# A change to a kernel

A Trainium2 kernel in Tile. Each change is traced through the code before it is run; then its result is given, and at the end why.

## The inputs

From the reference program:

~~~python
D_MODEL = 1024
BATCH = 1
SEQ = 512
DEPTH = 2
CHUNK = 64
QBLOCK = 128
HEAD_DIM = 64
HEADS_A = 8
HEADS_B = 8
WIDTH_A = HEADS_A * HEAD_DIM
WIDTH_B = HEADS_B * HEAD_DIM
D_MIX = WIDTH_A + WIDTH_B
IDX_HEADS = 8
IDX_DIM = 64
TOPK_MAX = 256
N_BUCKETS = 32
MAX_DISTANCE = 128
ALPHA = (2.0 * DEPTH) ** 0.25
DN_BETA = (8.0 * DEPTH) ** -0.25
LN_EPS = 1e-5
SPLIT_SIZES = (WIDTH_A, WIDTH_A, WIDTH_A, WIDTH_A,
               WIDTH_B, WIDTH_B, WIDTH_B, WIDTH_B,
               IDX_HEADS * IDX_DIM, IDX_DIM, IDX_HEADS)
N_IN = int(sum(SPLIT_SIZES))
SPLIT_POINTS = tuple(int(v) for v in np.cumsum(SPLIT_SIZES)[:-1])
V_COLS = ((2 * WIDTH_A, 3 * WIDTH_A), (4 * WIDTH_A + 2 * WIDTH_B, 4 * WIDTH_A + 3 * WIDTH_B))
kernel_name = "hybrid_stickbreak_dsa_deepnorm"
_drawn_inputs = setup_inputs
def setup_inputs(seed: int = 0) -> dict:
    key = jax.random.key(seed)
    k_x, k_in, k_out, k_g, k_b, k_rb = jax.random.split(key, 6)
    x = jax.random.normal(k_x, (BATCH, SEQ, D_MODEL), jnp.float32)
    col_scale = np.ones((N_IN,), np.float32)
    for lo, hi in V_COLS:
        col_scale[lo:hi] = DN_BETA
    w_in = (jax.random.normal(k_in, (DEPTH, D_MODEL, N_IN), jnp.float32)
            * (D_MODEL ** -0.5) * jnp.asarray(col_scale))
    w_out = jax.random.normal(k_out, (DEPTH, D_MIX, D_MODEL), jnp.float32) * (D_MIX ** -0.5) * DN_BETA
    ln_g = 1.0 + 0.02 * jax.random.normal(k_g, (DEPTH, D_MODEL), jnp.float32)
    ln_b = 0.02 * jax.random.normal(k_b, (DEPTH, D_MODEL), jnp.float32)
    rel_bias = 0.5 * jax.random.normal(k_rb, (N_BUCKETS, HEADS_B), jnp.float32)
    return {"x": x, "w_in": w_in, "w_out": w_out, "ln_g": ln_g, "ln_b": ln_b,
            "rel_bias": rel_bias}
def setup_inputs(seed=0):
    import zlib
    import numpy as np
    out = dict(_drawn_inputs(seed))
    spreads = {}
    factors = {'rel_bias': 6.778}
    for name, (base, spread) in spreads.items():
        noise = np.random.default_rng([zlib.crc32(name.encode()), seed]).standard_normal(out[name].shape)
        drawn = base * np.exp(spread * noise) if base else spread * noise
        out[name] = __import__('jax').numpy.asarray(drawn.astype(out[name].dtype))
    for name, factor in factors.items():
        out[name] = (out[name] * factor).astype(out[name].dtype)
    return out
~~~

## The kernel

This version passes the check below.

~~~python
import math
from contextlib import ExitStack
import numpy as np
import concourse.bass as bass
import concourse.tile as tile
from concourse import mybir
from concourse._compat import with_exitstack
from concourse.masks import make_identity
F32 = mybir.dt.float32
F32R = mybir.dt.float32r
BF16 = mybir.dt.bfloat16
AF = mybir.ActivationFunctionType
ALU = mybir.AluOpType
P = 128
D = 1024
S = 512
DEPTH = 2
KC = D // P
NTB = S // P
HD = 64
W256 = 256
TOPK = 128
IDX_HEADS = 8
N_BUCKETS = 32
MAX_DISTANCE = 128
ALPHA = (2.0 * DEPTH) ** 0.25
LN_EPS = 1e-5
SCALE = 1.0 / math.sqrt(HD)
NREL = 640
MASKED = -1.0e30
INADMISSIBLE = -1.0e38
TAKEN = -3.0e38
COL = {
    "A": {"q": 0, "k": 512, "v": 1024, "g": 1536},
    "B": {"q": 2048, "k": 2560, "v": 3072, "g": 3584},
}
GROUPS = [("A", 0), ("A", 1), ("B", 0), ("B", 1)]
def fills(l):
    f = [("I", 1, "q", 11), ("A", 0, "k", 17), ("A", 0, "q", 23)]
    f += [("A", 0, "v", 27), ("A", 1, "g", 30), ("B", 0, "g", 33)] if l == 0 else [("A", 1, "g", 28), ("B", 0, "g", 32)]
    f += [("A", 1, "k", 36), ("A", 1, "q", 39), ("A", 1, "v", 43), ("A", 0, "g", 47), ("B", 1, "g", 49), ("B", 0, "k", 52), ("B", 0, "q", 55)]
    f += [("B", 0, "v", 61), ("B", 1, "k", 66), ("B", 1, "q", 70), ("B", 1, "v", 77)]
    return [(u[:3], u[3]) for u in f]
UNITS = [("I", 0, "q")] + [u for u, _ in fills(0)]
SLOTS = 24 + 64
WEIGHT = (1.0, 1.0, 1.0, 1.0)
FRAC = (0.25, 0.5)
GATE_EXP = 8
P1 = (78, 82, 86, 90)
SPLITS = (76, 78, 81, 85)
SPLIT6 = 84
PREP = (77, 86)
RATE = 1.65
def unit_col(u):
    kind, i, c = u
    return (4096 if kind == "I" else COL[kind][c]) + i * W256
def t5_bucket(rel):
    half = N_BUCKETS // 2
    max_exact = half // 2
    ret = np.where(rel > 0, half, 0)
    n = np.abs(rel)
    edges = [8, 12, 16, 23, 32, 46, 64, 91]
    large = max_exact - 1 + sum((n >= e).astype(np.int64) for e in edges)
    return ret + np.where(n < max_exact, n, large)
@with_exitstack
def tile_hybrid(ctx: ExitStack, tc: tile.TileContext, xt, x, w_in, w_ki, w_out, ln_g, ln_b, rel_bias, onehot, out, depth=DEPTH):
    nc = tc.nc
    V, A, G, T = nc.vector, nc.scalar, nc.gpsimd, nc.tensor
    const = ctx.enter_context(tc.tile_pool(name="const", bufs=1))
    big = ctx.enter_context(tc.tile_pool(name="big", bufs=1))
    wp = ctx.enter_context(tc.tile_pool(name="wp", bufs=4))
    qp = ctx.enter_context(tc.tile_pool(name="qp", bufs=3))
    kp = ctx.enter_context(tc.tile_pool(name="kp", bufs=3))
    vp = ctx.enter_context(tc.tile_pool(name="vp", bufs=2))
    gp = ctx.enter_context(tc.tile_pool(name="gp", bufs=3))
    wk = ctx.enter_context(tc.tile_pool(name="wk", bufs=3))
    tp = ctx.enter_context(tc.tile_pool(name="tp", bufs=2))
    sm = ctx.enter_context(tc.tile_pool(name="sm", bufs=4))
    PS = bass.MemoryType.PSUM
    ppj = ctx.enter_context(tc.tile_pool(name="ppj", bufs=3, space=PS))
    pz = ctx.enter_context(tc.tile_pool(name="pz", bufs=2, space=PS))
    ptr = ctx.enter_context(tc.tile_pool(name="ptr", bufs=2, space=PS))
    po = ctx.enter_context(tc.tile_pool(name="po", bufs=1, space=PS))
    dp = ctx.enter_context(tc.tile_pool(name="dp", bufs=1, space=bass.MemoryType.DRAM))
    ctx.enter_context(tc.manual_schedule(engines={mybir.EngineType.PE, mybir.EngineType.Activation, mybir.EngineType.DVE, mybir.EngineType.Pool}))
    XH = big.tile([P, NTB, KC, P], F32R, name="XH")
    XL = big.tile([P, NTB, KC, P], F32R, name="XL")
    XN = big.tile([P, NTB, D], F32, name="XN")
    M = big.tile([P, 8, S], F32, name="M")
    AT = [[big.tile([P, 13 * P], F32R, name=f"AT{i}{j}") for j in range(2)] for i in range(2)]
    OM = [big.tile([P, S + 1], F32, name=f"OM{i}") for i in range(2)]
    mask = [const.tile([P, P * (b + 1)], BF16, name=f"mask{b}") for b in range(NTB)]
    ident = const.tile([P, P], F32, name="ident")
    identb = const.tile([P, P], BF16, name="identb")
    mhalf = const.tile([P, 1], F32, name="mhalf")
    f_dram = dp.tile([8, NREL], F32, name="f_dram")
    def at_block(t, sb, q0, nq):
        o = sb * 384 + q0 * P
        return t[:, o : o + nq * P]
    def constants():
        make_identity(nc, ident)
        V.tensor_copy(identb, ident)
        V.memset(mask[0], 0.0)
        V.memset(mask[0][0:64, 64:P], MASKED)
        V.memset(mhalf, -0.5)
        for t in OM:
            V.memset(t[:, S : S + 1], 1.0)
        for i in range(2):
            for j in range(2):
                V.memset(at_block(AT[i][j], 3, 2, 1).bitcast(F32), 0.0)
    def split(hi, lo, src, lo_engine=V):
        A.activation(hi, src, AF.Copy)
        lo_engine.tensor_tensor(lo, src, hi, ALU.subtract)
    def twin(dst, src):
        nc.sync.dma_start(dst.bitcast(F32), src.bitcast(F32))
    class Stream:
        def __init__(self, specs):
            self.specs, self.raw, self.done = specs, {}, {}
            self.loaded = self.ready = self.want = 0
        def load(self, upto, pieces=1):
            while self.loaded <= min(upto, self.ready + 1, len(self.specs) - 1):
                i = self.loaded
                src, n = self.specs[i]
                raw = wp.tile([P, 1024], F32, tag="raw", name=f"raw{i}", bufs=2)
                for j in range(pieces):
                    c = slice(j * n // pieces, (j + 1) * n // pieces)
                    nc.sync.dma_start(raw[:, c], src[:, c])
                self.raw[i] = raw
                self.loaded += 1
        def prep(self, upto, lo_engine=G):
            while self.ready <= min(upto, len(self.specs) - 1):
                i = self.ready
                n = self.specs[i][1]
                self.load(i)
                raw = self.raw.pop(i)
                hi = wp.tile([P, 1024], F32R, tag="whi", name=f"whi{i}")
                lo = wp.tile([P, 1024], F32R, tag="wlo", name=f"wlo{i}")
                A.activation(hi[:, :n], raw[:, :n], AF.Copy)
                for c in (slice(0, n // 2), slice(n // 2, n)):
                    lo_engine.tensor_tensor(lo[:, c], raw[:, c], hi[:, c], ALU.subtract)
                self.done[i] = (hi, lo)
                self.ready += 1
                self.load(i + 2)
        def get(self, i, ahead=2):
            self.prep(i)
            self.want = i + ahead
            return self.done[i]
        def prep_ahead(self):
            self.prep(self.want)
    def units(l):
        u = [u for u, _ in fills(l)]
        return ["ki", ("I", 0, "q")] + u if l == 0 else [("A", 0, "v"), "ki", ("I", 0, "q")] + u
    specs, index = [], {}
    for l in range(depth):
        for unit in units(l):
            index[l, unit] = len(specs)
            if unit == "ki":
                specs.append((w_ki[l], 8 * 72))
            else:
                specs += [(w_in[l, UNITS.index(unit), c], 1024) for c in range(2)]
        index[l, "o"] = len(specs)
        specs += [(w_out[l, half, mt], 1024) for half in range(2) for mt in range(4)]
    stream = Stream(specs)
    later = []
    def flush():
        while later:
            later.pop(0)()
    def run(gen):
        for _ in gen:
            flush()
            stream.prep_ahead()
        flush()
    def mm3(o, w, kc, first, last):
        o = o.rearrange("p (a b) -> p a b", b=P)
        T.matmul(o, w[0], XH[:, :, kc, :], start=first, stop=False)
        T.matmul(o, w[0], XL[:, :, kc, :], start=False, stop=False)
        T.matmul(o, w[1], XH[:, :, kc, :], start=False, stop=last)
    def project_t(l, unit, evac):
        n = 72 if unit == "ki" else P
        for c in range(1 if unit == "ki" else 2):
            w = stream.get(index[l, unit] + c)
            acc = ppj.tile([P, S], F32, tag="pj", name="pj")[:n]
            for kc in range(KC):
                mm3(acc, [t[:, kc * n : (kc + 1) * n] for t in w], kc, kc == 0, kc == KC - 1)
                if kc == KC - 1:
                    later.append(lambda c=c, acc=acc: evac(c, acc))
                yield 648
    def project_v(l, unit, vt):
        i = index[l, unit]
        stream.prep(i + 1)
        w = [stream.done[i + h] for h in range(2)]
        vv = vt.rearrange("p t (a r) -> p t a r", r=256)
        for tb in range(NTB):
            if tb:
                stream.want = i + min(tb + 1, 3)
            acc = ppj.tile([P, S], F32, tag="pj", name="pjv")[:, :W256]
            for kc in range(KC):
                whi, wlo = (t[:, (kc % 4) * W256 : (kc % 4 + 1) * W256] for t in w[kc // 4])
                T.matmul(acc, XH[:, tb, kc, :], whi, start=kc == 0, stop=False)
                T.matmul(acc, XL[:, tb, kc, :], whi, start=False, stop=False)
                T.matmul(acc, XH[:, tb, kc, :], wlo, start=False, stop=kc == KC - 1)
                if kc == KC - 1:
                    later.append(lambda tb=tb, acc=acc: evac_v(vv, tb, acc))
                yield 324
    def evac_v(vv, tb, p):
        src = p.rearrange("p (a r d) -> p a r d", r=2, d=HD)
        hi = [vv[:, tb, :, 192 * r : 192 * r + HD] for r in range(2)]
        for r in range(2):
            A.activation(hi[r], src[:, :, r, :], AF.Copy)
        for r in range(2):
            V.tensor_tensor(vv[:, tb, :, HD + HD * r : 2 * HD + HD * r], src[:, :, r, :], hi[r], ALU.subtract)
    def evac_q(tiles, c, p):
        q = qp.tile([P, 2, S], F32R, tag="q", name="q")
        tiles[c] = q
        A.activation(q[0:64, 0, :], p[0:64], AF.Copy)
        A.activation(q[64:128, 1, :], p[64:128], AF.Copy)
        V.tensor_tensor(q[64:128, 0, :], p[0:64], q[0:64, 0, :], ALU.subtract)
        V.tensor_tensor(q[0:64, 1, :], p[64:128], q[64:128, 1, :], ALU.subtract)
    def evac_k(tiles, c, p):
        k = kp.tile([P, 4, S], F32R, tag="k", name="k")
        tiles[c] = k
        A.activation(k[0:64, 0, :], p[0:64], AF.Copy)
        A.activation(k[64:128, 2, :], p[64:128], AF.Copy)
        V.tensor_tensor(k[0:64, 1, :], p[0:64], k[0:64, 0, :], ALU.subtract)
        V.tensor_tensor(k[64:128, 3, :], p[64:128], k[64:128, 2, :], ALU.subtract)
        twin(k[64:128, 0:2, :], k[0:64, 0:2, :])
        twin(k[0:64, 2:4, :], k[64:128, 2:4, :])
    def load_x(kc, n):
        raw = XN.rearrange("p a b -> p (a b)")[:, kc * S : (kc + n) * S]
        nc.sync.dma_start(raw, xt[:, kc * S : (kc + n) * S])
    def split_x(kc):
        src = XN.rearrange("p a b -> p (a b)")[:, kc * S : (kc + 1) * S].rearrange("p (a b) -> p a b", b=P)
        split(XH[:, :, kc, :], XL[:, :, kc, :], src)
    def first_units(evac_ki, evac_qi):
        done = []
        raws = kp.tile([P, 4, S], F32, tag="k", name="raws").rearrange("p a b -> p (a b)")
        raws = [vp.tile([P, NTB, 4 * P], F32, tag="v", name="raw0").rearrange("p a b -> p (a b)"), raws[:, :1024], raws[:, 1024:]]
        for i in range(3):
            done.append(tuple(wp.tile([P, 1024], F32R, tag=tag, name=f"{tag}{i}") for tag in ("whi", "wlo")))
        bias["oh"] = kp.tile([P, 4, S], F32, tag="k", name="oh").rearrange("p a b -> p (a b)")
        accs = [ppj.tile([P, S], F32, tag="pj", name="pj") for _ in range(2)]
        warm = tp.tile([P, S], F32, tag="t", name="warm").bitcast(BF16)
        V.memset(warm[:, :S], 0.0)
        idle = po.tile([P, S], F32, tag="o", name="idle")
        for _ in range(9):
            T.matmul(idle, warm[:, :P], warm[:, :S], start=True, stop=True)
        accs.append(po.tile([P, S], F32, tag="o", name="pjo"))
        cuts = [0, 1, 2, 4, 6, 8]
        for a, b in zip(cuts, cuts[1:]):
            load_x(a, b - a)
            for i in range(3):
                n = specs[i][1] // 8
                nc.sync.dma_start(raws[i][:, a * n : b * n], specs[i][0][:, a * n : b * n])
        stream.loaded = stream.ready = 3
        stream.load(4)
        for a, b in zip(cuts, cuts[1:]):
            for kc in range(a, b):
                split_x(kc)
                if kc == a:
                    for i in range(3):
                        n = specs[i][1] // 8
                        c = slice(a * n, b * n)
                        split(done[i][0][:, c], done[i][1][:, c], raws[i][:, c], lo_engine=G)
                for i in range(3):
                    n = specs[i][1] // 8
                    mm3(accs[i][:n], [t[:, kc * n : (kc + 1) * n] for t in done[i]], kc, kc == 0, kc == KC - 1)
            if a == 0:
                constants()
            if b == 6:
                stream.prep(3, V)
        for i in range(3):
            stream.done[i] = done[i]
        evac_ki(0, accs[0][:72])
        for c in range(2):
            evac_qi(c, accs[c + 1])
        stream.prep(4)
    bias = {}
    def load_bias_table():
        oh = bias["oh"]
        nc.sync.dma_start(oh[:N_BUCKETS, :NREL], onehot)
        nc.sync.dma_start(oh[:N_BUCKETS, NREL : NREL + 8], rel_bias)
    def make_bias_table(second):
        oh = bias["oh"]
        f_sb = oh[:8, 1024 : 1024 + NREL]
        c = slice(512, NREL) if second else slice(0, 512)
        n = c.stop - c.start
        pf = po.tile([P, S], F32, tag="o", name="pf")
        T.matmul(pf[:8, :n], oh[:N_BUCKETS, NREL : NREL + 8], oh[:N_BUCKETS, c], start=True, stop=True)
        A.activation(f_sb[:, c], pf[:8, :n], AF.Copy, scale=1.0 / SCALE)
        if second:
            nc.sync.dma_start(f_dram, f_sb)
    def load_residual():
        for tb in range(NTB):
            nc.sync.dma_start(XN[:, tb], x[tb * P : (tb + 1) * P, :])
    def qk(q, slot, k, ks, qb, n):
        lhs = q[:, slot, qb * P : (qb + 1) * P]
        return (lhs, k[:, ks, :n]), (lhs, k[:, ks + 1, :n])
    class Block:
        def __init__(self, qb):
            self.qb, self.n = qb, P * (qb + 1)
        def product(self, q, slot, k, ks, mask=None, cols=None, spare=False):
            nn = max(self.n, 256)
            self.z = ptr.tile([P, S], F32, tag="tr", name="z") if spare else pz.tile([P, S], F32, tag="z", name="z")
            (a, b), (c, d) = qk(q, slot, k, ks, self.qb, nn)
            T.matmul(self.z[:, :nn], a, b, start=True, stop=False)
            if mask is not None:
                T.matmul(self.z[:, cols], identb, mask, start=False, stop=False, skip_group_check=True)
            T.matmul(self.z[:, :nn], c, d, start=False, stop=True)
        def transpose(self):
            self.tr = ptr.tile([P, S], F32, tag="tr", name="tr")
            for sb in range(self.qb + 1):
                T.transpose(self.tr[:, sb * P : (sb + 1) * P], self.p[:, sb * P : (sb + 1) * P], ident)
        def blocks(self, t):
            b = t[:, self.qb * P : self.qb * P + P]
            return bass.AP(tensor=b.tensor, offset=b.offset, ap=[list(b.ap[0]), [384, self.qb + 1], [1, P]])
        def evacuate(self, at):
            self.src = self.tr[:, : self.n].rearrange("p (s c) -> p s c", c=P)
            A.activation(self.blocks(at[0]), self.src, AF.Copy)
        def evacuate_lo(self, at):
            V.tensor_tensor(self.blocks(at[1]), self.src, self.blocks(at[0]), ALU.subtract)
    turn = {"om": 0, "at": 0}
    def layer(l):
        last_layer = l == depth - 1
        st = {}
        QKV = {}
        absw = sm.tile([P, NTB, 8], F32, tag="absw", name="absw", bufs=1)
        sgn = sm.tile([P, NTB, 8], F32, tag="sgn", name="sgn", bufs=1)
        scores = [None]
        made = set()
        def evac_ki(c, p):
            st["ki"] = ki = kp.tile([P, 4, S], F32R, tag="k", name="ki")
            st["wt"] = tp.tile([P, S], F32, tag="t", name="wt")
            V.tensor_copy(st["wt"][64:72], p[64:72])
            A.activation(ki[0:64, 0, :], p[0:64], AF.Copy)
            V.tensor_tensor(ki[0:64, 1, :], p[0:64], ki[0:64, 0, :], ALU.subtract)
            twin(ki[64:128, 0:2, :], ki[0:64, 0:2, :])
        def head_weights():
            wt = st.pop("wt")
            tw = ptr.tile([P, S], F32, tag="tr", name="tw")
            for tb in range(NTB):
                T.transpose(tw[:, tb * 8 : (tb + 1) * 8], wt[64:72, tb * P : (tb + 1) * P], ident[64:72, 64:72])
            tv = tw[:, : NTB * 8].rearrange("p (a b) -> p a b", b=8)
            V.tensor_scalar(sgn, tv, 0.0, 2.0, ALU.is_ge, ALU.mult)
            V.tensor_scalar(sgn, sgn, -1.0, None, ALU.add)
            V.tensor_tensor(absw, tv, sgn, ALU.mult)
        def gate(pair, p):
            s = tp.tile([P, S], F32, tag="t", name="sig")
            if pair < GATE_EXP:
                A.activation(s, p, AF.Sigmoid)
            else:
                A.activation(s, p, AF.Exp, scale=-1.0)
                V.tensor_scalar(s, s, 1.0, None, ALU.add)
                V.reciprocal(s, s)
            mixed = [("o", pair, h) in made for h in range(2)]
            rows = [slice(0, P)] if mixed[0] == mixed[1] else [slice(0, HD), slice(HD, P)]
            for r, m in zip(rows, mixed):
                if m:
                    V.tensor_tensor(s[r], p[r], s[r], ALU.mult)
                    G.tensor_tensor(M[r, pair, :], M[r, pair, :], s[r], ALU.mult)
                else:
                    V.tensor_tensor(M[r, pair, :], p[r], s[r], ALU.mult)
            made.add(("g", pair))
        def mix(pair, s, o, engine=G):
            hi, lo = (slice(0, 64), slice(64, 128)) if s == 0 else (slice(64, 128), slice(0, 64))
            t = tp.tile([P, S], F32, tag="t", name="mixt")
            A.activation(t[hi], o[lo], AF.Copy)
            if ("g", pair) in made:
                V.tensor_tensor(t[hi], o[hi], t[hi], ALU.add)
                engine.tensor_tensor(M[hi, pair, :], M[hi, pair, :], t[hi], ALU.mult)
            else:
                V.tensor_tensor(M[hi, pair, :], o[hi], t[hi], ALU.add)
            made.add(("o", pair, s))
        def mix_split(pairs, tbs, lo_engine=G):
            src = M[:, pairs, tbs.start * P : tbs.stop * P].rearrange("p m (a b) -> p m a b", b=P)
            hi, lo = (t[:, tbs, pairs, :].rearrange("p a m b -> p m a b") for t in (XH, XL))
            split(hi, lo, src, lo_engine=lo_engine)
        def project(unit):
            kind, i, c = unit
            g = (kind, i)
            if c == "v":
                QKV[unit] = vp.tile([P, NTB, 4 * P], F32R, tag="v", name="vt")
                return project_v(l, unit, QKV[unit])
            if c == "g":
                return project_t(l, unit, lambda j, p: gate(2 * GROUPS.index(g) + j, p))
            QKV[unit] = [None, None]
            evac = evac_q if c == "q" else evac_k
            return project_t(l, unit, lambda j, p: evac(QKV[unit], j, p))
        class Index(Block):
            def __init__(self, h, qb):
                super().__init__(qb)
                self.h = h
            def stage0(self):
                q = QKV["I", self.h // 4, "q"][self.h % 4 // 2]
                self.product(q, self.h % 2, st["ki"], 0, spare=(3 * self.h + self.qb) % 2 == 0)
            def stage1(self):
                self.r = wk.tile([P, S], F32, tag="w", name="relu")
                A.activation(self.r[:, : self.n], self.z[:, : self.n], AF.Relu, scale=absw[:, self.qb, self.h : self.h + 1])
            def stage2(self):
                qb, h, n = self.qb, self.h, self.n
                if h == 0:
                    if qb == 1:
                        for b in range(1, NTB):
                            scores.append(gp.tile([P, S], F32, tag="g", name=f"scores{b}")[:, : P * (b + 1)])
                    V.tensor_scalar(scores[qb], self.r[:, :n], sgn[:, qb, h : h + 1], None, ALU.mult)
                else:
                    V.scalar_tensor_tensor(scores[qb], self.r[:, :n], sgn[:, qb, h : h + 1], scores[qb], op0=ALU.mult, op1=ALU.add)
                if h == IDX_HEADS - 1:
                    V.memset(scores[qb][0:64, n - 64 : n], INADMISSIBLE)
        class Head:
            def __init__(self, kind, i, hh):
                self.kind, self.i, self.hh = kind, i, hh
                self.pair, self.s = 2 * GROUPS.index((kind, i)) + hh // 2, hh % 2
                self.at = AT[turn["at"] % 2]
                turn["at"] += 1
            def operands(self):
                q, k = (QKV[self.kind, self.i, c][self.hh // 2] for c in "qk")
                return q, self.s, k, 2 * self.s
            def load(self):
                h = 4 * self.i + self.hh
                self.g = gp.tile([P, S], F32, tag="g", name="gbias")
                base = f_dram[h : h + 1, 0:S]
                nc.sync.dma_start(self.g, bass.AP(tensor=base.tensor, offset=base.offset, ap=[[1, P], [1, S]]))
                self.mn, self.sums, self.rec = (sm.tile([P, NTB], F32, tag=t, name=t) for t in ("mn", "sums", "rec"))
            def values(self):
                vt = QKV[self.kind, self.i, "v"]
                self.o = po.tile([P, S], F32, tag="o", name="o")
                for n, (sb, q0, j) in enumerate((sb, q0, j) for sb, q0 in ((0, 0), (1, 1), (2, 2), (3, 2)) for j in range(2)):
                    T.matmul(self.o[:, q0 * P :], vt[:, sb, self.hh * P : (self.hh + 1) * P], at_block(self.at[j], sb, q0, NTB - q0), start=n == 0, stop=n == 7)
        class Stick(Block):
            def __init__(self, head, qb):
                super().__init__(qb)
                self.head = head
            def stage0(self):
                self.product(*self.head.operands())
            def stage1(self):
                n = self.n
                self.om = OM[turn["om"] % 2]
                turn["om"] += 1
                self.p = wk.tile([P, S], F32, tag="w", name="be")
                A.activation(self.om[:, S - n : S], self.z[:, :n], AF.Sigmoid, scale=-SCALE)
                A.activation(self.p[:, :n], self.z[:, :n], AF.Sigmoid, scale=SCALE)
                for t, fill in ((self.om[:, S - P : S], 1.0), (self.p[:, n - P : n], 0.0)):
                    G.affine_select(out=t, in_=t, compare_op=ALU.is_gt, fill=fill, base=0, pattern=[[-1, P]], channel_multiplier=1)
            def stage2(self):
                n = self.n
                rev = self.om[:, S - n : S][:, ::-1]
                V.tensor_tensor_scan(rev, rev, rev, 1.0, ALU.mult, ALU.min)
                V.tensor_tensor(self.p[:, :n], self.p[:, :n], self.om[:, S + 1 - n : S + 1], ALU.mult)
        class Soft(Block):
            def __init__(self, head, qb):
                super().__init__(qb)
                self.head = head
            def stage0(self):
                if self.qb == 0:
                    self.head.load()
                self.product(*self.head.operands(), mask=mask[self.qb], cols=slice(0, self.n))
            def stage1(self):
                h, n, b = self.head, self.n, slice(self.qb, self.qb + 1)
                self.p = wk.tile([P, S], F32, tag="w", name="p")
                p = self.p[:, :n]
                V.tensor_tensor_reduce(out=p, in0=self.z[:, :n], in1=h.g[:, :n][:, ::-1], scale=-SCALE, scalar=3.0e38, op0=ALU.add, op1=ALU.min, accum_out=h.mn[:, b])
            def stage1b(self):
                h, b = self.head, slice(self.qb, self.qb + 1)
                p = self.p[:, : self.n]
                A.activation(p, p, AF.Exp, bias=h.mn[:, b], scale=-1.0, accum_out=h.sums[:, b])
            def stage2(self):
                h, b = self.head, slice(self.qb, self.qb + 1)
                p = self.p[:, : self.n]
                V.reciprocal(h.rec[:, b], h.sums[:, b])
                V.tensor_scalar(p, p, h.rec[:, b], None, ALU.mult)
        tasks = [Index(h, qb) for h in range(IDX_HEADS) for qb in range(1, NTB)]
        for kind, i in GROUPS:
            for hh in range(4):
                head = Head(kind, i, hh)
                tasks += [(Stick if kind == "A" else Soft)(head, qb) for qb in range(NTB)]
        def p1(tb, mts=range(3)):
            def add(acc):
                r = residual(tb, 0)
                V.scalar_tensor_tensor(r, r, ALPHA, acc, op0=ALU.mult, op1=ALU.add)
            return out_project(0, mts, tb, add)
        def residual(tb, half):
            return XN[:, tb, half * S : (half + 1) * S]
        def out_project(half, mts, tb, evac):
            acc = ppj.tile([P, S], F32, tag="pj", name="pjo")
            n = 0
            for mt in mts:
                w = stream.done[index[l, "o"] + 4 * half + mt]
                for j in range(2):
                    m = 2 * mt + j
                    whi, wlo = (t[:, j * S : (j + 1) * S] for t in w)
                    T.matmul(acc, XH[:, tb, m, :], whi, start=n == 0, stop=False)
                    T.matmul(acc, XL[:, tb, m, :], whi, start=False, stop=False)
                    n += 1
                    T.matmul(acc, XH[:, tb, m, :], wlo, start=False, stop=n == 2 * len(mts))
                    if n == 2 * len(mts):
                        later.append(lambda: evac(acc))
                    yield 648
        queue, total = [], 0
        pins = [(0, 7 * 648)]
        for unit, by in fills(l):
            total += 16 * 648
            queue.append(lambda unit=unit: project(unit))
            pins.append((by, total))
        pins.append((P1[0], total))
        for tb, by in enumerate(P1[1:]):
            total += 6 * 648
            queue.append(lambda tb=tb: p1(tb))
            pins.append((by, total))
        def warp(s):
            if s < 24:
                return s
            a = int(s) // 4 * 4
            f = s - a
            return a + sum(w * min(1.0, max(0.0, f - i)) for i, w in enumerate(WEIGHT))
        def target(s):
            s = warp(s)
            for (a, ca), (b, cb) in zip(pins, pins[1:]):
                if s <= b:
                    return ca + (cb - ca) * max(0.0, (s - a) / max(b - a, 1e-9))
            return total
        st["done"] = 0
        st["gen"] = None
        def fill(s):
            while st["done"] < target(s) - 300:
                if st["gen"] is None:
                    if not queue:
                        return
                    st["gen"] = queue.pop(0)()
                step = next(st["gen"], None)
                if step is None:
                    st["gen"] = None
                else:
                    st["done"] += step
        rounds = [qb for _ in range(TOPK // 8) for qb in range(1, NTB)]
        def topk_rounds(s):
            n = 48 - len(rounds)
            for _ in range(min(int(RATE * (warp(s + 1) - 25)) - n, len(rounds))):
                qb = rounds.pop(0)
                m8 = sm.tile([P, 8], F32, tag=f"m8{qb}", name="m8", bufs=2)
                V.max(m8, scores[qb])
                V.match_replace(scores[qb], m8, scores[qb], TAKEN)
                if not rounds:
                    for b in range(1, NTB):
                        V.tensor_scalar(mask[b], scores[b], -2.0e38, MASKED, ALU.is_gt, ALU.mult)
        if l:
            QKV["A", 0, "v"] = nxt["v"]
        qi = [None, None]
        QKV["I", 0, "q"] = qi
        if l == 0:
            first_units(evac_ki, lambda c, p: evac_q(qi, c, p))
        else:
            run(project_t(l, "ki", evac_ki))
            run(project(("I", 0, "q")))
        fill(0)
        head_weights()
        def at(t):
            return tasks[t] if 0 <= t < len(tasks) else None
        for s in range(SLOTS + 3):
            done, old = at(s - 3), at(s - 2)
            done = done if isinstance(done, (Stick, Soft)) and done.qb == NTB - 1 else None
            old = old if isinstance(old, (Stick, Soft)) else None
            if at(s):
                tasks[s].stage0()
            if at(s - 1):
                tasks[s - 1].stage2()
            if at(s):
                tasks[s].stage1()
            flush()
            fill(s + FRAC[0])
            if old:
                old.transpose()
                old.evacuate(old.head.at)
            if isinstance(at(s), Soft):
                tasks[s].stage1b()
            if old:
                old.evacuate_lo(old.head.at)
            if s in SPLITS:
                tb = SPLITS.index(s)
                mix_split(slice(0, 6), slice(tb, tb + 1))
            if s == SPLIT6:
                mix_split(slice(6, 7), slice(0, NTB))
            if 25 <= s:
                topk_rounds(s)
            fill(s + FRAC[1])
            if done:
                done.head.values()
                last = s == SLOTS + 2
                mix(done.head.pair, done.head.s, done.head.o, V if last else G)
            fill(s + 1)
            stream.prep_ahead()
            if l == 0 and s == 1:
                load_residual()
                load_bias_table()
            if l == 0 and s in (6, 9):
                make_bias_table(s == 9)
            if s == 72:
                gb = kp.tile([P, 2, D], F32, tag="k", name="gb")
                for j, t in enumerate((ln_g, ln_b)):
                    row = t[l : l + 1, :]
                    nc.sync.dma_start(gb[:, j, :], bass.AP(tensor=row.tensor, offset=row.offset, ap=[[0, P], [1, D]]))
            if s == PREP[0]:
                stream.prep(index[l, "o"] + 2)
            if s == PREP[1]:
                stream.prep(index[l, "o"] + 3)
        run(st["gen"] or ())
        assert not queue
        o0 = index[l, "o"]
        for tb in range(len(P1) - 1, NTB):
            run(p1(tb))
        mix_split(slice(7, 8), slice(0, NTB), V)
        stream.prep(o0 + 4)
        stats = sm.tile([P, NTB, 2, 6], F32, tag="stats", name="stats", bufs=1)
        for tb in range(NTB):
            def add(acc):
                r = residual(tb, 0)
                V.tensor_tensor(r, acc, r, ALU.add)
                V.bn_stats(stats[:, tb, 0, :], r)
            run(out_project(0, (3,), tb, add))
            if tb == 1:
                stream.prep(o0 + 6)
        stream.prep(o0 + 7)
        def normalise(tb, acc):
            r = residual(tb, 1)
            V.scalar_tensor_tensor(r, r, ALPHA, acc, op0=ALU.mult, op1=ALU.add)
            V.bn_stats(stats[:, tb, 1, :], r)
            mv = sm.tile([P, 2], F32, tag="mv", name="mv")
            V.bn_aggr(mv, stats[:, tb].rearrange("p a b -> p (a b)"))
            rs = sm.tile([P, 2], F32, tag="rs", name="rs")
            V.tensor_scalar(rs[:, 0:1], mv[:, 1:2], LN_EPS, None, ALU.add)
            G.tensor_tensor(rs[:, 1:2], rs[:, 0:1], mhalf, ALU.pow)
            for half in range(2):
                r = residual(tb, half)
                V.scalar_tensor_tensor(r, r, mv[:, 0:1], gb[:, 0, half * S : (half + 1) * S], op0=ALU.subtract, op1=ALU.mult)
            for half in range(2):
                r = residual(tb, half)
                V.scalar_tensor_tensor(r, r, rs[:, 1:2], gb[:, 1, half * S : (half + 1) * S], op0=ALU.mult, op1=ALU.add)
                if last_layer:
                    nc.sync.dma_start(out[tb * P : (tb + 1) * P, half * S : (half + 1) * S], r)
        def turn_over(tb):
            for c in range(2):
                tr = ptr.tile([P, S], F32, tag="tr", name="trx")
                for k in range(4):
                    T.transpose(tr[:, k * P : (k + 1) * P], XN[:, tb, (4 * c + k) * P : (4 * c + k + 1) * P], ident)
                hi = XH[:, tb, 4 * c : 4 * c + 4, :].rearrange("p a b -> p (a b)")
                lo = XL[:, tb, 4 * c : 4 * c + 4, :].rearrange("p a b -> p (a b)")
                A.activation(hi, tr, AF.Copy)
                V.tensor_tensor(lo, tr, hi, ALU.subtract)
        for tb in range(NTB):
            gen = out_project(1, range(4), tb, lambda acc: normalise(tb, acc))
            if tb == 3 and not last_layer:
                next(gen), next(gen), next(gen)
                stream.prep(o0 + 8)
                next(gen), next(gen)
                stream.prep(o0 + 9)
            run(gen)
            if tb and tb < 3 and not last_layer:
                turn_over(tb - 1)
        if not last_layer:
            unit = ("A", 0, "v")
            nxt["v"] = vp.tile([P, NTB, 4 * P], F32R, tag="v", name="vt")
            gen = project_v(l + 1, unit, nxt["v"])
            for tb in range(NTB):
                for _ in range(KC):
                    next(gen)
                flush()
                stream.prep_ahead()
                if tb < 2:
                    turn_over(tb + 2)
            run(gen)
        return
    nxt = {}
    for l in range(depth):
        layer(l)
def pack(inputs):
    x = np.asarray(inputs["x"])[0]
    w_in, w_out = np.asarray(inputs["w_in"]), np.asarray(inputs["w_out"])
    n = w_in.shape[0]
    w = w_in.reshape(n, 8, P, -1)
    units = []
    for u in UNITS:
        cols = w[..., unit_col(u) : unit_col(u) + W256]
        if u[2] == "v":
            cols = cols.reshape(n, 2, 4, P, W256).transpose(0, 1, 3, 2, 4)
        else:
            cols = cols.reshape(n, 8, P, 2, P).transpose(0, 3, 2, 1, 4)
        units.append(cols.reshape(n, 2, P, 1024))
    units = np.stack(units, axis=1)
    wo = w_out.reshape(n, 4, 2, P, 2, S).transpose(0, 4, 1, 3, 2, 5)
    rel = P - 1 - np.arange(NREL)
    onehot = (t5_bucket(rel)[None, :] == np.arange(N_BUCKETS)[:, None]).astype(np.float32)
    return {
        "xt": np.ascontiguousarray(x.reshape(S, KC, P).transpose(2, 1, 0)).reshape(P, KC * S),
        "x": np.ascontiguousarray(x),
        "w_in": units,
        "w_ki": np.ascontiguousarray(w[..., 4608:4680].transpose(0, 2, 1, 3)).reshape(n, P, 8 * 72),
        "w_out": np.ascontiguousarray(wo).reshape(n, 2, 4, P, 1024),
        "ln_g": np.ascontiguousarray(inputs["ln_g"]),
        "ln_b": np.ascontiguousarray(inputs["ln_b"]),
        "rel_bias": np.ascontiguousarray(inputs["rel_bias"]),
        "onehot": onehot,
    }
def kernel(**inputs):
    import concourse.bacc as _bacc
    import concourse.tile as _tile
    from concourse.bass_utils import run_bass_kernel_spmd as _run
    nc = _bacc.Bacc("TRN2", target_bir_lowering=False, num_devices=1)
    packed = pack(inputs)
    arrays, args = {}, []
    for name, a in packed.items():
        arrays[f"in_{name}_dram"] = a
        args.append(nc.dram_tensor(f"in_{name}_dram", a.shape, mybir.dt.from_np(a.dtype), kind="ExternalInput").ap())
    args.append(nc.dram_tensor("out_0_dram", (S, D), F32, kind="ExternalOutput").ap())
    with _tile.TileContext(nc) as tc:
        tile_hybrid(tc, *args)
    r = _run(nc, [arrays], core_ids=[0])
    return r.results[0]["out_0_dram"].reshape(1, S, D)
~~~

## The check

Each version is built for the chip and then run in the instruction-level simulator with its race detector on. The run must end, and the outputs must be finite and agree with the reference within bounds. A version can fail by a data race, a semaphore race, a deadlock, NaN or inf, wrong values, a read of memory that it has not written, or a refusal by the build. The simulator fills memory that was never written with NaN and refuses most reads of bytes that still belong to an earlier tile. Tile gives a tile its slot at its first write; tiles of one tag take their slots in the order in which the code first writes them, while other ready work may be reordered; a deadlock over slots is found when the kernel is built.

## Change 1, to the kernel above

~~~diff
--- before.py
+++ after.py
@@ -38,7 +38,7 @@
 def fills(l):
     f = [("I", 1, "q", 11), ("A", 0, "k", 17), ("A", 0, "q", 23)]
     f += [("A", 0, "v", 27), ("A", 1, "g", 30), ("B", 0, "g", 33)] if l == 0 else [("A", 1, "g", 28), ("B", 0, "g", 32)]
-    f += [("A", 1, "k", 36), ("A", 1, "q", 39), ("A", 1, "v", 43), ("A", 0, "g", 47), ("B", 1, "g", 49), ("B", 0, "k", 52), ("B", 0, "q", 55)]
+    f += [("A", 1, "k", 36), ("A", 1, "q", 39), ("A", 1, "v", 43), ("A", 0, "g", 47), ("B", 1, "g", 49), ("B", 0, "k", 52), ("B", 0, "q", 55)] if l == 0 else [("A", 1, "k", 36), ("A", 1, "q", 39), ("A", 1, "v", 43), ("A", 0, "g", 47), ("B", 1, "g", 49), ("B", 0, "k", 52), ("B", 0, "q", 55)]
     f += [("B", 0, "v", 61), ("B", 1, "k", 66), ("B", 1, "q", 70), ("B", 1, "v", 77)]
     return [(u[:3], u[3]) for u in f]
 UNITS = [("I", 0, "q")] + [u for u, _ in fills(0)]
@@ -50,7 +50,7 @@
 SPLITS = (76, 78, 81, 85)
 SPLIT6 = 84
 PREP = (77, 86)
-RATE = 1.65
+RATE = 1.5
 def unit_col(u):
     kind, i, c = u
     return (4096 if kind == "I" else COL[kind][c]) + i * W256
~~~

### Trace

1. Hunk 1, `fills(l)`: the second `f +=` gets `if l == 0 else` with a second list; it touches the fill order, `UNITS` and the `pins`. Hunk 2, `RATE` 1.65 to 1.5: it touches `topk_rounds`, and so when `scores` (pool `gp`, tag "g", `bufs=3`) and `mask[1..3]` (bf16 const tiles) are finished.

2. Hunk 1 compared item by item: both arms hold A1 k 36, A1 q 39, A1 v 43, A0 g 47, B1 g 49, B0 k 52, B0 q 55. Does precedence drop anything? The right side of `f +=` parses as `X if l == 0 else Y` with X equal to Y, so 7 entries are added for either layer. `UNITS`, the packed weights and the pins are the same as before. This hunk has no effect.

3. Pace of the rounds. `rounds` has 16 x 3 = 48 entries, in order 1, 2, 3. `WEIGHT` is all ones, so `warp(s)` returns s. At iteration s the cumulative goal is int(RATE * (s - 24)).
   - Old: s=53 gives int(47.85) = 47; s=54 gives int(49.5), capped at 48. The masks are written in iteration 54.
   - New: s=25 gives 1, s=26 gives 3, s=40 gives 24, s=55 gives int(46.5) = 46, s=56 gives 48. Iteration 56 runs entries 46 and 47 (qb 2 and qb 3), then the mask loop.

4. Are the masks written before they are read? Index tasks fill 0..23 (8 heads x 3 blocks). Groups A0 and A1 take 32 tasks, 24..55. The first `Soft` task is 56, with qb=0, and it reads `mask[0]`, written in `constants()`. Task 57 reads `mask[1]` in iteration 57, after the mask loop of iteration 56 in program order. At 57 - 25 = 32 the product 1.5 * 32 is exactly 48, so rounding does not leave a round behind. The mask operand itself closes: the writes precede the first reads.

5. Who else wants the memory that the longer top-k keeps busy? The `scores` tiles come from `gp.tile([P, S], F32, tag="g", name=f"scores{b}")` for b = 1, 2, 3: three tiles in three slots, first written in iterations 1 to 3 by `stage2`. The same tag serves `self.g = gp.tile([P, S], F32, tag="g", name="gbias")` in `Head.load`. Its first write is the `nc.sync.dma_start(self.g, ...)` there. `Soft.stage0` calls it `if self.qb == 0`, so the first call is in iteration 56, before `topk_rounds(56)`.

6. Is any of the three slots free by then? Last accesses with the new rate:
   - scores[1]: its last max and match_replace is entry 45, in iteration 55, but `V.tensor_scalar(mask[b], scores[b], ...)` reads it in iteration 56.
   - scores[2]: entry 46, in iteration 56, then the mask read.
   - scores[3]: entry 47, in iteration 56, then the mask read.
   
   All three are held until the mask loop of iteration 56. With the old rate that loop ran in iteration 54, two iterations before the load, so the slots were released in time.

7. Can the DMA simply wait while VectorE catches up? In iteration 56 the order is `tasks[56].stage0()` (the gbias DMA), `tasks[55].stage2()`, `tasks[56].stage1()`, the fills and evacuations, then `topk_rounds(56)`. `Soft.stage1` issues `V.tensor_tensor_reduce(... in1=h.g[:, :n][:, ::-1] ...)` on VectorE, which needs the DMA's data. DVE is in the `manual_schedule` engine set, so its instructions keep the code's order, and the ScalarE/VectorE queues are strict FIFO, as the Trainium skill's PSUM page states. The max, match_replace and mask instructions therefore stand behind the reduce.

8. The cycle: the gbias DMA waits for a tag "g" slot; the first slot release waits for the mask loop on VectorE; the mask loop is behind `tensor_tensor_reduce` of task 56; that reduce waits for the gbias DMA. The sync queue's freedom to reorder does not help, since the blocked edge lies in the VectorE order. No fourth slot exists with `bufs=3`.

9. Is another tag disturbed? The `m8{qb}` tiles have `bufs=2`, each written by `V.max` and read by the next instruction, so a slower pace adds no holder. The PE and `ppj` order does not depend on `RATE`. Step 4's values would have been right if the slots had allowed them.

10. Weighing: hunk 1 is inert, the mask order holds, and the slot cycle in layer 0 arises on every schedule, because each edge is a data, slot or fixed-order edge. It should be met while slots are assigned at build, before any simulated value. The forecast is a deadlock at iteration 56 over the "g" slots.

Verdict before the run: it deadlocks (chance of passing: 4 in 100).

### Result

The version deadlocked.

~~~text
DeadlockException: Deadlock detected!
Tile gbias_2363 (needed by I-2364, InstDMACopy from kernel.py::422) is waiting for a slot of tag 'g' of pool 'gp' (bufs=3); all of that tag's slots are held by scores1_379, scores2_380, scores3_381.
Tile raw33_2413 (needed by I-2414, InstDMACopy from kernel.py::127) is waiting for a slot of tag 'raw' of pool 'wp' (bufs=2); all of that tag's slots are held by raw31_2216, raw32_2264.
If the tiles on a line above must be live at the same time, raise bufs= for their tag or give some of them another tag.
  line 713, in kernel: with _tile.TileContext(nc) as tc:
~~~

## Trying a fix

Steps 6 to 8 found it: `gbias_2363` waits for a tag 'g' slot of `gp` (`bufs=3`), held by `scores1_379`, `scores2_380` and `scores3_381`. A repair must finish all 48 rounds and the masks by iteration 55; shifting the goal's origin keeps `RATE = 1.5` and adds no memory.

~~~diff
--- before.py
+++ after.py
@@ -535,5 +535,5 @@
         def topk_rounds(s):
             n = 48 - len(rounds)
-            for _ in range(min(int(RATE * (warp(s + 1) - 25)) - n, len(rounds))):
+            for _ in range(min(int(RATE * (warp(s + 1) - 24)) - n, len(rounds))):
                 qb = rounds.pop(0)
                 m8 = sm.tile([P, 8], F32, tag=f"m8{qb}", name="m8", bufs=2)
~~~

At s=55 the goal is int(1.5 * 32) = 48, exactly, so the mask loop precedes the first `gbias` DMA of iteration 56 and its reduce. Iteration 25 now runs three rounds; the last `scores` writes come in iterations 22 to 24, so they are complete in code order. Per-row results do not change and no tile is added. The margin is one iteration; `raw33_2413` likely only waits behind the same cycle, a small remaining risk. Chance of passing: 95 in 100.

The patched version passed the check.

The run confirms that ending the rounds in iteration 55 removes the deadlock, the `raw33_2413` wait included; the patched version was not run on a chip. The patch cures the fault for the check and keeps `RATE = 1.5`. The rounds still start in iteration 25, but each goal below the cap rises by 1 or 2 rounds. "A repair must finish all 48 rounds" is too strong: a fourth slot or a separate tag for `gbias` would also break the cycle, if the memory has room for it; neither was tested.

## Why change 1 failed

A tile whose tag has no free slot waits for the last use of an earlier holder. That last use must not stand, in a manually ordered engine's stream, behind an instruction that needs the waiting tile. Tile's slot assignment and the `manual_schedule` order of DVE give the rule. Before the change, `RATE = 1.65` protected these lines: the mask loop ran in iteration 54, ahead of the first reduce that reads the bias.

On a chip. The build stops while the instructions are being ordered, so no program exists and nothing reaches a chip.

The trace in hindsight. The forecast was right. Steps 5 to 8 decided it and hold, and the arithmetic of step 3 holds when recounted. The message settles that all three slots are still held when the bias tile asks, as step 6 said. The trace did not foresee the second waiting tile. The patched version builds and passes with no edit to the `raw` tag or its stream, so that wait needed no cure of its own.

To carry over. When a rate or pace constant moves the last use of tiles that fill every slot of a tag, compute the iteration of that last use and compare it with the first write of the next tile of the tag, including where its reader stands in a manually ordered engine's stream.
